# A change to a kernel

A Trainium2 kernel in raw Bass. Each change is traced through the code before it is run; then its result is given, and at the end why.

## The inputs

From the reference program:

~~~python
D_MODEL = 1024
BATCH = 1
SEQ = 256
DEPTH = 2
BLOCK = 128
NORM_EPS = 1e-6
SWA_WINDOW = 128
SWA_HEADS = 4
SWA_KV_HEADS = 2
SWA_HEAD_DIM = 64
CONV_WIDTH = 256
CONV_K = 3
MLA_HEADS = 4
MLA_Q_RANK = 256
MLA_KV_RANK = 128
MLA_NOPE_DIM = 64
MLA_ROPE_DIM = 32
MLA_V_DIM = 64
ROPE_THETA = 10000.0
SB_HEADS = 4
SB_HEAD_DIM = 64
GROUP_WIDTH = 256
N_GROUPS = 4
D_MIX = GROUP_WIDTH * N_GROUPS
A_Q = SWA_HEADS * SWA_HEAD_DIM
A_KV = SWA_KV_HEADS * SWA_HEAD_DIM
SB_W = SB_HEADS * SB_HEAD_DIM
IN_SIZES = (A_Q, A_KV, A_KV,
            CONV_WIDTH, CONV_WIDTH, CONV_WIDTH,
            MLA_Q_RANK, MLA_KV_RANK, MLA_ROPE_DIM,
            SB_W, SB_W, SB_W,
            D_MIX)
D_IN = int(sum(IN_SIZES))
SPLIT_IDX = [int(v) for v in np.cumsum(IN_SIZES)[:-1]]
N_META = 16
DN_HEADS = 4
DN_DK = 128
DN_DV = 128
DN_KEY = DN_HEADS * DN_DK
DN_VAL = DN_HEADS * DN_DV
CONV_W = 4
CHUNK = 64
SA_HEADS = 8
SA_DH = 64
SA_W = SA_HEADS * SA_DH
IDX_HEADS = 8
IDX_DH = 64
K_MAX = 256
def setup_inputs(seed=0):
    out = dict(first_inputs(seed))
    for name, value in second_inputs(seed + 1).items():
        if name != "x":
            out[name + "_2"] = value
    return out
def setup_inputs(seed=0):
    import zlib
    import numpy as np
    out = dict(_drawn_inputs(seed))
    spreads = {}
    factors = {'attn_sinks': 2.828,
     'conv_b': 4.582,
     'mla_q_norm': 2.947,
     'dn_norm_g_2': 8.0,
     'b_grp_2': 8.0,
     'b_rtr_2': 7.144}
    for name, (base, spread) in spreads.items():
        noise = np.random.default_rng([zlib.crc32(name.encode()), seed]).standard_normal(out[name].shape)
        drawn = base * np.exp(spread * noise) if base else spread * noise
        out[name] = __import__('jax').numpy.asarray(drawn.astype(out[name].dtype))
    for name, factor in factors.items():
        out[name] = (out[name] * factor).astype(out[name].dtype)
    return out
~~~

## The kernel

This version passes the check below. Parts that the changes do not touch are left out, as marked.

~~~python
from contextlib import ExitStack
import numpy as np
import concourse.bass as bass
# ... lines 4 to 9 stand in the diff
P = 128
D = 1024
KC = D // P
SEQ = 256
META = 16
T = SEQ + META
LAYERS = 2
COL = [0, META, META + P]
# ... lines 18 to 21 left out
ONCE = (9, 10)
LASTING = (11, 12)
ALL_SLOTS = 13
SLOT = 2048
CEN_AT, ONCE_AT, APART = 6464, 10336, 3136
MQ, MKV, MKR, SV, DV, SQ, SK, DQ, DK, CB, CC, CX, GATE = 0, 2, 3, 4, 5, 7, 9, 10, 12, 14, 16, 18, 20
# ... lines 28 to 41 left out
EXPERTS = 32
GROUPS = 4
D_EXP = 256
PAIRS = EXPERTS // 2
PER_GROUP = EXPERTS // GROUPS
PAIRS_A_GROUP = PER_GROUP // 2
GROUP_SLOTS = P
EXPERT_SLOTS = GROUP_SLOTS // 2
CROWD = GROUP_SLOTS
NO_ROW = 4096
SENT = GROUPS - 1
ITEMS_MIX2 = ITEMS_P2 + ITEMS_WO
PAIR_ITEMS = 6
ITEMS_MOE = PAIR_ITEMS * PAIRS
# ... lines 56 to 60 left out
    after = {3: [("latent_sums",)], 5: [("latent_q",)], 6: [("latent_k",)], 7: [("latent_v",), ("latent_rot",)],
             8: [("tokens",)], 9: [("scores", 0)], 10: [("scores", 1)], 11: [("turn", 0)], 12: [("weigh", 0), ("scores", 2)],
             13: [("turn", 1)], 14: [("weigh", 1), ("scores", 3)], 15: [("turn", 2), ("square", 0)], 16: [("weigh", 2), ("norm", 0)],
             17: [("turn", 3)], 18: [("weigh", 3), ("square", 1)], 19: [("norm", 1), ("stick_z",)],
             20: [("stick_soft",), ("conv", 0)], 21: [("conv", 1)], 22: [("stick_sums",)], 23: [("square", 2)],
             24: [("stick_probs",)], 25: [("stick_out",), ("norm", 2), ("square", 3)], 26: [("norm", 3)]}
# ... lines 67 to 152 left out
def diagonal(t):
    w = min(ROWS[t], HALF)
    return [slice(b, b + w) for b in range(0, ROWS[t], w)]
# ... lines 156 to 165 left out
    at = 0
# ... lines 167 to 174 left out
NP1 = _columns(P1, [("w_uq", 2 * 384), ("w_ukv", 512), ("g_post", D)])
NP2 = _columns(P2, [("br", 36), ("wr", KC * 36), ("ln1_g", D), ("ln1_b", D), ("ln2_g", D), ("ln2_b", D)])
NLEV = 6
HALF = P // 2
# ... lines 179 to 185 stand in the diff
    def put(name, a, rows=slice(None)):
        lo, hi = CONSTS[name]
        c[rows, lo:hi] = np.asarray(a, np.float32).reshape(-1, hi - lo)
    p, f = np.arange(P)[:, None], np.arange(P)[None, :]
    put("ident", p == f)
    put("ones", np.ones((P, P)))
    put("tri", p >= f)
    put("upper", np.where(f >= p, 0.0, NEG))
    put("strict", f > p)
    causal = np.where(f <= p, 0.0, NEG)
    put("swa_mask", np.concatenate([np.where(f > p, 0.0, NEG), causal], 1))
    put("mla_mask", np.concatenate([0.0 * causal, causal], 1))
    pc, fc = np.arange(P)[:, None] % HALF, np.arange(HALF)[None, :]
    put("ident_c", pc == fc)
    put("lev_u", (pc // 2 == fc // 2) & (pc % 2 < 1) & (fc % 2 >= 1))
# ... lines 201 to 204 left out
    put("lev_l", np.concatenate(lev, 1))
    rot = np.zeros((P, P))
# ... lines 207 to 210 left out
    put("rot", rot)
    r96 = np.zeros((P, 32))
# ... lines 213 to 215 left out
    put("rot96", r96)
    half = np.float32(10000.0) ** (-np.arange(16, dtype=np.float32) / np.float32(16))
    put("freq", np.tile(half, 8)[:, None])
    inv = np.float32(1.0) / (np.float32(10000.0) ** (np.arange(0, 64, 2, dtype=np.float32) / np.float32(64)))
    ang = (np.arange(T, dtype=np.float32)[:, None] * inv[None, :]).astype(np.float32)
    put("cos", np.tile(np.cos(ang).T, (4, 1)))
    put("sin", np.tile(np.sin(ang).T, (4, 1)))
    sel = np.zeros((P, 4 * P))
    selb = np.zeros((P, 4 * P))
    for h in range(4):
        sel[h, h * P:(h + 1) * P] = 1.0
        selb[32 + h, h * P:(h + 1) * P] = 1.0
    put("sel", sel)
    put("selb", selb)
    key = np.arange(T)[None, :]
# ... lines 231 to 240 stand in the diff
    return c
class Linked:
    def __init__(self, eng, own):
        self.eng, self.own, self.n = eng, own, {}
# ... lines 245 to 249 left out
def moe_order():
    order = [("up", 0, h, e) for h in range(2) for e in range(2)]
    for i in range(1, PAIRS + 1):
        if i < PAIRS:
# ... lines 254 to 256 left out
class Ring:
    def __init__(self):
        self.slot, self.landed, self.after = {}, {}, {}
        self.count, self.last = {}, {}
        mixers = 0
        for blk, n in ((1, ITEMS1), (2, ITEMS_MIX2)):
            for l in range(LAYERS):
# ... lines 264 to 266 left out
                if blk == 2:
                    own = [self.slot[2, l, i] for i in range(ITEMS_P2 - 2, ITEMS_MIX2)]
                    rest = [*range(SLOTS, SLOTS + MORE_SLOTS), *own[2:], *LASTING]
                    places = own[0:2] + list(ONCE) + rest
                    cycle = own[0:2] + list(ONCE[:1]) + rest
                    while len(places) < len(moe_order()):
                        places += cycle
                    for j, (kind, i, h, e) in enumerate(moe_order()):
                        if kind == "up":
                            freed = ("up_used", 2 * PAIRS * l + 2 * i + h + 1)
                        else:
                            freed = ("down_used", PAIRS * l + i + 1)
# ... lines 279 to 283 left out
        self.after[item] = self.last.get(slot)
        self.last[slot] = freed
def program(nc, A, out):
    with ExitStack() as ctx:
        def sb(name, *shape):
            return ctx.enter_context(nc.sbuf_tensor(name, [P, *shape], F32))
        layer_sems = []
        def sem(name):
            return ctx.enter_context(nc.semaphore(name))
# ... lines 293 to 295 left out
        ring = sb("ring", SLOTS, SLOT)
        projT = sb("projT", N2, T)
        res = sb("res", 3, D)
        hT = sb("hT", KC, T)
        prm = sb("prm", max(NP1, NP2))
        few = sb("few_now", NF)
        cst = sb("cst", NC_)
        cosT = sb("cosT", SEQ)[:, :]
# ... lines 304 to 311 stand in the diff
        comb_dram = nc.dram_tensor("comb_dram", (EXPERTS, T), F32, kind="Internal").ap()
        items = Ring()
        def more(at, *shape):
            n = int(np.prod(shape))
            v = arena[:, at:at + n]
            if len(shape) == 2:
                v = v.rearrange("p (a b) -> p a b", b=shape[1])
            if len(shape) == 3:
# ... lines 320 to 325 stand in the diff
        ident, ones, tri = const("ident"), const("ones"), const("tri")
        few_all = const("few")
        slot_in = [sem(f"slot_in{i}") for i in range(ALL_SLOTS)]
        ring_used = sem("ring_used")
# ... lines 330 to 347 left out
        rows_fetched = sem("rows_fetched")
# ... lines 349 to 377 left out
        names_2 = [
                 "gates_in", "gates_log_ready", "decay_sums_ready", "gate_rows_done", "gate_rows_copied",
# ... lines 380 to 385 left out
                 "state_step_done", "state_ready", "z_sigmoid_ready", "delta_squares",
                 "delta_rms_ready", "delta_gated", "rope_ready", "index_done",
                 "index_relu_ready", "index_summed"]
        names_3 = [
# ... lines 390 to 396 stand in the diff
                 "group_sums_copied", "experts_back", "group_tokens_ready",
                 ]
        in_place_of = {"all_turned": "pair_gathered", "all_cleared": "pair_sigmoid_ready", "all_stored": "pair_tokens_copied",
# ... lines 400 to 406 stand in the diff
        def s(n):
            return S[n]
        def place_of(slot):
            if slot < SLOTS:
                return ring[:, slot, :]
            if slot in ONCE:
                return arena[:, ONCE_AT + SLOT * (slot - ONCE[0]):ONCE_AT + SLOT * (slot - ONCE[0] + 1)]
            if slot == LASTING[0]:
                return prm[:, NP2 - 4 * D:NP2 - 2 * D]
            at = (NQ if slot == SLOTS + 2 else AQ) * T + (slot - SLOTS) % 2 * SLOT
            return projT.rearrange("p c t -> p (c t)")[:, at:at + SLOT]
# ... lines 418 to 430 left out
        block = ctx.enter_context(nc.Block())
# ... lines 432 to 465 left out
        def _(sp):
            freed_by = {"ring_used": ring_used, "up_used": up_used, "down_used": down_used}
            def load(item, src):
# ... lines 469 to 472 left out
                sp.dma_start(halves_of(slot), src if len(src.shape) == 3 else src.rearrange("p (f n) -> p f n", f=2))\
# ... lines 474 to 542 left out
        def blocks3(i, small_i, second=0):
            own = slice(256 * second, 256 * second + 256)
# ... lines 545 to 552 left out
        assert a3 <= 20 * T
# ... lines 554 to 564 left out
        upw, ad = more(ad, 2, SLOT)
        downw, ad = more(ad, SLOT)
        rtmp, _ = more(ONCE_AT + len(ONCE) * SLOT, T)
# ... lines 568 to 570 left out
        masks = [const("mla_mask")[:, P:2 * P], projT[:, NV + 2, :], projT[:, NV + 3, :]]
# ... lines 572 to 580 left out
        rstd = small[:, 0:4]
        ssum = small[:, 4:8]
        mx = small[:, 8:16]
        rsum = small[:, 16:24]
        sinkn = small[:, 24:32]
        eps6 = small[:, 32:33]
        eps5 = small[:, 33:34]
        nega = small[:, 34:35]
        lnm = small[:, 36:40]
        kdf = small[:, 120:132]
        neg_e = small[:, 48:60]
        max8 = small[:, 60:68]
        ssq = small[:, 68:72]
        wi = small[:, 72:96]
# ... lines 595 to 612 stand in the diff
        chosen_rows = [late_rows[:, 0], hT.rearrange("p k n -> p (k n)")[:, 0:D], late_rows[:, 1]]
        flag = ctx.enter_context(nc.sbuf_tensor("flag", [P, 1], I32))
        def branch(eng):
            eng.wait_ge(s("crowded_ready"), 1)
# ... lines 617 to 621 left out
        def bc(ap, n, axis):
            shape = list(ap.shape)
            shape.insert(axis, n)
            return ap.unsqueeze(axis).broadcast_to(shape)
# ... lines 626 to 631 left out
        def job_qk(job, h):
            t = job[1]
            first, nk, _ = job_keys(job)
            qc = slice(COL[t], COL[t] + ROWS[t])
            kcols = slice(first, first + nk)
            r = slice(64 * (h % 2), 64 * (h % 2) + 64)
            if job[0] == "swa":
                r = slice(64 * (h // 2), 64 * (h // 2) + 64)
# ... lines 640 to 656 left out
        def job_scores(job):
            rows, nk = ROWS[job[1]], job_keys(job)[1]
            return halves(0, nk)[0:rows]
# ... lines 660 to 686 left out
        def pe_turn(pe, jobs, j):
            job = jobs[j]
            rows = ROWS[job[1]]
            first, _, tiles = job_keys(job)
# ... lines 691 to 694 left out
            for kt in tiles:
                c0 = COL[kt] - first
                for h in range(4):
                    tr = pe.transpose(ps[0:ROWS[kt], turned_bank(job, kt), h * rows:(h + 1) * rows],
                                      sbuf[0:rows, j % 2, score_place(job, h), c0:c0 + ROWS[kt]], ident[0:rows, 0:rows])
            tr.then_inc(s("probs_turned"), 1)
        def pe_weigh(pe, jobs, j):
            job = jobs[j]
            rows = ROWS[job[1]]
# ... lines 704 to 715 left out
        def vec_mask(v, V, jobs, j):
            job = jobs[j]
            rows = ROWS[job[1]]
            _, nk, _ = job_keys(job)
# ... lines 720 to 732 left out
        def act_exp(a, L, jobs, j):
            job = jobs[j]
            rows = ROWS[job[1]]
            _, nk, _ = job_keys(job)
# ... lines 737 to 745 left out
        def vec_norm(v, V, jobs, j):
            job = jobs[j]
            rows = ROWS[job[1]]
            _, nk, _ = job_keys(job)
# ... lines 750 to 756 left out
        def act_turned(a, L, jobs, j):
            job = jobs[j]
            rows = ROWS[job[1]]
# ... lines 760 to 764 left out
        def act_out(a, L, jobs, j):
            job = jobs[j]
            rows = ROWS[job[1]]
# ... lines 768 to 784 left out
        def _(pe):
# ... lines 786 to 799 left out
            def head_turn(b, t, src):
                n = ROWS[t]
                banks = head_banks(b, t)
                for half in range(len(banks)):
# ... lines 804 to 813 left out
                    for k in range(KC // len(banks)):
                        c = 4 * half + k
                        tr = pe.transpose(ps[:, banks[half], n * k:n * k + n], src[0:n, c * P:(c + 1) * P], ident[0:n, 0:n])
                    tr.then_inc(head_turned, 1)
# ... lines 818 to 847 left out
            for k in range(KC):
                if k >= 4:
                    pe.wait_ge(head_act if k % 2 else head_vec, k // 2 - 1)
                for t in range(2):
                    tr = pe.transpose(ps[:, k % 4, t * P:(t + 1) * P], xn[:, t, k * P:(k + 1) * P], ident)
                tr.then_inc(head_turned, 1)
            for l in range(LAYERS):
# ... lines 855 to 861 left out
                for step in mixer_order_1():
# ... lines 863 to 898 left out
                    elif kind == "tokens":
                        pe.wait_ge(s("latent_v_copied"), 1)
                        pe.wait_ge(s("projection_copied"), DV + 2)
                        for t in range(2):
                            cs = slice(COL[t + 1], COL[t + 1] + P)
                            pe.transpose(ps[:, 4, t * P:(t + 1) * P], projT[:, SV, cs], ident)
                            for c in range(2):
                                tr = pe.transpose(ps[:, 0, (2 * t + c) * P:(2 * t + c + 1) * P], projT[:, DV + c, cs],
                                                  ident)
                        tr.then_inc(s("values_turned"), 1)
# ... lines 909 to 953 left out
            for l in range(LAYERS):
# ... lines 955 to 960 left out
                def router_turn(p, t):
                    n = ROWS[t]
                    for half in range(2):
# ... lines 964 to 970 left out
                        tr.then_inc(s("router_in_turned"), 1)
# ... lines 972 to 1010 left out
                for step in steps(l):
# ... lines 1012 to 1028 left out
                    elif kind == "gate_columns":
# ... lines 1030 to 1032 left out
                        tr.then_inc(s("gate_cols_done"), 1)
# ... lines 1034 to 1043 left out
                    elif kind == "tokens":
# ... lines 1045 to 1048 left out
                        tr.then_inc(s("seven_written"), 1)
# ... lines 1050 to 1091 left out
                    elif kind == "a_turn":
# ... lines 1093 to 1099 left out
                        if c < META_JOB:
                            for t in (1, 2):
                                for kt, (k0, kn) in enumerate(KEY_TILES[0:t + 1]):
                                    for h in range(2):
                                        b, at = (2 + t, (2 * kt + h) * P) if kt < 2 else (2, h * P)
                                        tr = pe.transpose(ps[0:kn, b, at:at + P], s2[:, t - 1, h, k0:k0 + kn], ident)
                        else:
                            for i in range(2 * HEAD_PAIRS):
                                tr = pe.transpose(ps[0:META, 3, META * i:META * (i + 1)], s0[0:META, i, :],
                                                  ident[0:META, 0:META])
                        tr.then_inc(s("probs_turned"), 1)
# ... lines 1111 to 1143 left out
                    if kind == "keys":
# ... lines 1145 to 1147 left out
                        for h in range(4):
                            tr = pe.transpose(ps[0:n, bx, h * P:(h + 1) * P], cv[:, h, cs], ident)
                        tr.then_inc(s("delta_keys_turned"), 1)
# ... lines 1151 to 1162 left out
                    elif kind == "values_in":
                        pe.wait_ge(s("conv_silu_ready"), 12)
                        for h in range(4):
                            tr = pe.transpose(ps[0:n, 7, h * P:(h + 1) * P], cv[:, 8 + h, cs], ident)
                        tr.then_inc(s("seven_written"), 1)
                    elif kind == "lower":
# ... lines 1169 to 1171 left out
                        for h in range(4):
                            for r in diagonal(t):
                                tr = pe.matmul(ps[r, by, h * w:(h + 1) * w], uT[t][r, h, r], ident[r, r], start=True, stop=True)
                        if t:
                            low, high = diagonal(t)
                            pe.wait_ge(s("delta_keys_copied"), upper_made["keys", t])
                            for h in range(4):
                                tr = pe.matmul(ps[high, bx, h * w:(h + 1) * w], uT[t][low, h, high], ident[low, low],
                                               start=True, stop=True)
                        tr.then_inc(s("lower_done"), 1)
                    elif kind == "level_p":
# ... lines 1183 to 1191 left out
                        for h in range(4):
                            if t and i == levels(t) - 1:
                                low, high = diagonal(t)
# ... lines 1195 to 1264 left out
                def turn_group(g):
                    if g:
                        pe.wait_ge(s("group_selected"), g + 1)
                        pe.wait_ge(s("pair_rows_copied"), 2 * (PAIRS_A_GROUP * g - 3))
                    if g == GROUPS - 1:
                        for t in tiles:
                            n = ROWS[t]
                            tr = pe.transpose(ps[:, 4, COL[t]:COL[t] + n], xsel[0:n, t, :], ident[0:n, 0:n])
                        tr.then_inc(s("group_turned"), 1)
# ... lines 1274 to 1281 left out
                    mm.then_inc(s("group_places_in"), 1)
# ... lines 1283 to 1286 left out
                for t in tiles:
                    for u in range(t0, t + 1):
                        m = ROWS[u]
                        mm = pe.matmul(ps[:, 7, 32 * t:32 * t + 32], const("strict" if u == t else "ones")[0:m, :],
# ... lines 1291 to 1299 left out
                def expert_all(i, e):
# ... lines 1301 to 1312 left out
                    for d in range(KC):
                        if d >= 4:
                            pe.wait_ge(s("all_summed"), n * KC + (d - 3 + KC))
# ... lines 1316 to 1319 left out
                    pe.wait_ge(s("all_summed"), n * KC + 2 * KC)
                def experts_all():
                    drain()
                    pe.wait_ge(s("all_lined"), 1)
                    for t in tiles:
                        tr = pe.transpose(ps[0:EXPERTS, 7, COL[t]:COL[t] + ROWS[t]], lg[0:ROWS[t], t, 320:352],
                                          ident[0:ROWS[t], 0:ROWS[t]])
                    tr.then_inc(s("all_turned"), 1)
                    pe.wait_ge(s("all_copied"), 1)
                    with pe.Fori(0, PAIRS) as i:
                        for e in range(2):
                            expert_all(i, e)
                    for t in norm_order(l):
                        for d in range(KC):
# ... lines 1334 to 1337 left out
                            tr = pe.matmul(o, yacc[:, d, COL[t]:COL[t] + ROWS[t]], ident, start=True, stop=True)
                            if d == KC - 1 or d == 3 and t == 2:
                                tr.then_inc(s("experts_back"), 1)
                def up_half(i, h):
                    w = [expert_in(pe, ("up", l, i, h, e)) for e in range(2)]
                    pe.wait_ge(s("pair_tokens_copied"), copies_of(i) - (h == 0))
                    if h == 0 and i:
                        pe.wait_ge(s("pair_hidden_ready"), i)
# ... lines 1346 to 1351 left out
                def turn(i):
                    pe.wait_ge(s("pair_hidden_ready"), i + 1)
                    for f in range(2):
                        tr = pe.transpose(ps[:, 1, P * f:P * (f + 1)], xh[:, P * f:P * (f + 1)], ident)
                    tr.then_inc(s("pair_hidden_turned"), 1)
                def down(i):
                    w = [expert_in(pe, ("down", l, i, 0, e)) for e in range(2)]
                    pe.wait_ge(s("pair_hidden_copied"), i + 1)
# ... lines 1360 to 1407 stand in the diff
                    if q == 0:
                        pe.wait_ge(s("pairs_turned_copied"), g + 1)
                        if g:
# ... lines 1411 to 1418 stand in the diff
                    gather_pair(0)
# ... lines 1420 to 1425 stand in the diff
                            add_up(i - 2)
                        if q == 1:
                            turn_pairs(g)
                        if q == 2 and g + 1 < GROUPS:
                            turn_group(g + 1)
                        up_half(i, 1)
                        if i % 2 and i + 1 < PAIRS:
# ... lines 1433 to 1437 left out
                        elif i % 2 and i + 1 < PAIRS:
                            gather_two(i + 1, 1)
                    def back(t):
                        for half in range(2):
                            pe.wait_ge(s("group_sums_copied"), 2 * (GROUPS - 1) + half + 1)
                            mm = pe.matmul(ps[0:ROWS[t], 2 * t + half, :], xselT[:, COL[t]:COL[t] + ROWS[t]],
# ... lines 1444 to 1446 left out
                    turn(PAIRS - 1)
                    add_up(PAIRS - 2)
                    down(PAIRS - 1)
                    add_up(PAIRS - 1)
                    back(1)
                    if t0 == 0:
                        for q in range(4):
                            mm = pe.matmul(ps[32 * q:32 * q + META, 0, 0:256], xselT[:, 0:META],
# ... lines 1455 to 1470 left out
        def _(a):
# ... lines 1472 to 1601 left out
            for l in range(LAYERS):
# ... lines 1603 to 1610 left out
                for step in steps(l):
# ... lines 1612 to 1620 left out
                    elif kind == "gates":
                        a.wait_ge(s("gates_in"), 1)
# ... lines 1623 to 1661 left out
                    elif kind == "lower":
# ... lines 1663 to 1668 left out
                        if t:
                            high = diagonal(t)[1]
# ... lines 1671 to 1712 left out
                    elif kind == "index":
                        _, t, q = step
# ... lines 1715 to 1762 left out
                for norm in range(2):
# ... lines 1764 to 1807 left out
                    def expert_all(i, e):
                        n = i * 2 + e
                        a.wait_ge(s("all_summed"), n * KC + KC)
# ... lines 1811 to 1820 left out
                    def experts_all():
                        a.wait_ge(s("all_copied"), 1)
                        a.wait_ge(rows_fetched, 16 * (GROUPS * l + 1))
# ... lines 1824 to 1829 left out
                    def tokens_in(i):
                        for half in range(2):
                            a.wait_ge(s("pair_gathered"), copies_of(i) - 1 + half)
# ... lines 1833 to 1840 left out
                    def turned_in():
                        a.wait_ge(s("group_turned"), 1)
                        a.activation(xselT[:, COL[t0]:T], ps[:, 4, COL[t0]:T], ACT.Copy)\
                            .then_inc(s("group_turned_copied"), 1)
                    def gate_sigmoid(i):
                        a.wait_ge(up_used, 2 * PAIRS * l + 2 * i + 2)
                        if i:
                            a.wait_ge(s("pair_hidden_ready"), i)
# ... lines 1849 to 1883 left out
        def _(v):
# ... lines 1885 to 2031 left out
            for l in range(LAYERS):
# ... lines 2033 to 2043 left out
                for step in steps(l):
# ... lines 2045 to 2051 left out
                        V(v.tensor_copy(gsm[64:72, :], projT[64:72, SM, :]), s("gates_in"))
# ... lines 2053 to 2110 left out
                    elif kind == "index":
                        _, t, q = step
                        nk = COL[t] + ROWS[t]
                        v.wait_ge(s("index_relu_ready"), 4 * (t - 1) + q + 1)
                        for h in range(2):
                            w = wi[:, 8 * t + 2 * q + h:8 * t + 2 * q + h + 1]
                            x = rl[:, 2 * (q % 2) + h, 0:nk]
                            if q == 0 and h == 0:
                                caus = const("caus" if t == 1 else "caus2")[:, 0:nk]
# ... lines 2120 to 2220 left out
                    elif kind == "level_q":
# ... lines 2222 to 2226 left out
                        if t and last:
                            low, high = diagonal(t)
# ... lines 2229 to 2295 left out
                desc = bc(const("desc"), nt, 1)
# ... lines 2297 to 2305 left out
                def select(g):
                    for t in tiles:
                        n = ROWS[t]
                        ins = v.tensor_scalar(xsel[0:n, t, :], const("slots")[0:n], lg[0:n, t, 384 + g:385 + g], None,
                                              ALU.is_equal)
                    ins.then_inc(s("group_selected"), 1)
                    v.wait_ge(s("group_selected"), g + 1)
# ... lines 2313 to 2320 left out
                for k in range(2):
# ... lines 2322 to 2325 left out
                    V(v.tensor_tensor(c(320, 32), c(320, 32), desc, ALU.mult))
# ... lines 2327 to 2335 left out
                V(v.tensor_tensor(c(99, 1), c(98, 1), c(96, 1), ALU.subtract), s("choices_ready"))
                V(v.tensor_reduce(mx[:, 1:2], lg[:, 2, 388:392], AX, ALU.max))
                codes = const("row_codes").rearrange("p (t r) -> p t r", r=2)[:, t0:, :]
                V(v.tensor_tensor(c(320, 32), c(352, 32), bc(codes[:, :, 0], 32, 2), ALU.mult))
# ... lines 2340 to 2356 left out
                V(v.scalar_tensor_tensor(out=mx[:, 0:1], in0=mx[:, 0:1], scalar=float(GROUP_SLOTS // EXPERT_SLOTS),
# ... lines 2358 to 2360 left out
                def expert_all(i, e):
# ... lines 2362 to 2375 left out
                    for d in range(KC):
                        v.wait_ge(s("all_down_done"), n * KC + (d + 1))
                        v.tensor_tensor(yacc[:, d, :], yacc[:, d, :], ps[:, 4 + d % 4, 0:T], ALU.add)\
                            .then_inc(s("all_summed"), 1)
                    v.wait_ge(s("all_summed"), n * KC + 2 * KC)
                def experts_all():
                    v.tensor_tensor(c(320, 32), c(132, 32), c(196, 32), ALU.add).then_inc(s("all_lined"), 1)
                    v.wait_ge(s("all_turned"), 1)
                    v.wait_ge(rows_fetched, 16 * (GROUPS * l + 1))
                    v.memset(yacc, 0.0).then_inc(s("all_cleared"), 1)
                    v.wait_ge(s("all_cleared"), 1)
                    v.tensor_copy(combT[0:EXPERTS], ps[0:EXPERTS, 7, 0:T]).then_inc(s("all_copied"), 1)
                    v.sem_inc(s("all_summed"), KC)
                    with v.Fori(0, PAIRS) as i:
# ... lines 2390 to 2393 left out
                    VA(v.tensor_scalar(group_tokens, const("slots")[:, 0:GROUPS], 0.0, float(NO_ROW), ALU.mult, ALU.add))
                    v.sem_inc(s("group_tokens_ready"), GROUPS - 1)
                    v.sem_inc(s("group_sums_copied"), 2 * SENT)
                    chosen_added(VA)
                VP = Linked(v, s("pair_vec_order"))
                def select_pairs(g):
                    v.wait_ge(s("group_places_in"), g + 1)
                    VP(v.tensor_copy(xplaces, ps[:, 5, 0:3 * PER_GROUP]))
                    v.tensor_tensor(psel, bc(const("slots")[:, 0:EXPERT_SLOTS], PER_GROUP, 1),
                                    bc(xplaces[:, 0:PER_GROUP], EXPERT_SLOTS, 2), ALU.is_equal)\
                        .then_inc(s("pairs_selected"), 1)
                    v.wait_ge(s("pairs_selected"), g + 1)
                    if g == 0:
                        return
# ... lines 2408 to 2432 stand in the diff
                        v.wait_ge(sums_sent, 16 * (SENT * l + g))
                    v.tensor_copy(xy[:, 0:512], ps[:, 6, :]).then_inc(s("group_sums_copied"), 1)
                def chosen_added(VC):
                    v.wait_ge(chosen_in, 16 * (3 * l + nt))
                    for t in norm_order(l):
                        n = ROWS[t]
# ... lines 2439 to 2446 stand in the diff
                            if g:
                                sums_in(g - 1)
# ... lines 2449 to 2461 stand in the diff
                select_pairs(0)
                crowded = branch(v)
                with v.If(crowded < 1):
# ... lines 2465 to 2480 left out
        def _(g):
# ... lines 2482 to 2498 left out
            def send(l, group):
                g.wait_ge(s("group_sums_copied"), 2 * group + 2)
                if group:
                    g.wait_ge(sums_sent, 16 * (SENT * l + group))
                elif l == 0:
                    g.wait_ge(zeros_out, 16 * LAYERS)
                g.indirect_dma_start(chosen[l], bass.IndirectOffsetOnAxis(ap=group_tokens[:, group:group + 1], axis=0),
                                     xy, None, bounds_check=T - 1, oob_is_err=False).then_inc(sums_sent, 16)
            for l in range(LAYERS):
                G = Linked(g, s("pool_order"))
                levl = const("lev_l").rearrange("p (i m) -> p i m", m=HALF)
                for step in order:
# ... lines 2511 to 2520 left out
                    if step[0] == "lower" and t:
                        low, high = diagonal(t)
                        G(g.memset(yF[t][high, :, low], 0.0))
                    G(g.tensor_tensor(lS[t][0:n], lT[t][0:n], bc(levl[0:n, i, 0:min(n, HALF)], 4, 1), ALU.mult),
# ... lines 2525 to 2531 left out
                for group in range(GROUPS):
                    g.wait_ge(s("group_tokens_ready"), group + 1)
                    if group == 0:
                        g.wait_ge(rows_stored, 16 * (3 * l + len(tiles_of(l))))
                    if GROUPS * l + group:
                        g.wait_ge(rows_fetched, 16 * (GROUPS * l + group))
                    g.indirect_dma_start(xrows, None, normed_rows,
                                         bass.IndirectOffsetOnAxis(ap=group_tokens[:, group:group + 1], axis=0),
                                         bounds_check=T - 1, oob_is_err=False).then_inc(rows_fetched, 16)
# ... lines 2541 to 2548 left out
def _ins(inputs):
# ... lines 2550 to 2571 left out
    def rows(v):
# ... lines 2573 to 2611 left out
~~~

## The check

Each version is built for the chip and then run in the instruction-level simulator with its race detector on. The run must end, and the outputs must be finite and agree with the reference within bounds. A version can fail by a data race, a semaphore race, a deadlock, NaN or inf, wrong values, a read of memory that it has not written, or a refusal by the build. The simulator fills memory that was never written with NaN and refuses most reads of bytes that still belong to an earlier tile. The race detector takes semaphore waits and drains, with what follows from them, as order. Queue order serves between TensorE's matmuls and transposes, except in the row-tile case below; on another engine it does not order a compute instruction's write after an earlier compute instruction's read, whatever the distance. It also counts as data races, when nothing orders them, two engines on one PSUM bank and 32-partition quadrant, reads included; two matmuls from different row tiles of one tiling mode into one bank and quadrant; and two Pool instructions in which different Q7 cores both read or both write the same 16 partitions, the cores being counted from each operand's start partition. A wait on an engine's compute instruction covers its earlier compute instructions. Most reads of SBUF or PSUM bytes last written under another tensor's name are refused, padding included.

## Change 1, to the kernel above

~~~diff
--- before.py
+++ after.py
@@ -4,6 +4,7 @@
 from concourse import mybir
 F32 = mybir.dt.float32
 I32 = mybir.dt.int32
+F32R = mybir.dt.float32r
 ALU = mybir.AluOpType
 ACT = mybir.ActivationFunctionType
 AX = mybir.AxisListType.X
@@ -179,7 +180,7 @@
 NC_ = _columns(CONSTS, [("ident", P), ("ones", P), ("freq", 1), ("few", 2 * LAYERS * NF), ("tri", P), ("upper", P), ("strict", P),
                         ("swa_mask", 2 * P), ("mla_mask", 2 * P), ("ident_c", HALF), ("lev_u", HALF), ("lev_l", NLEV * HALF),
                         ("rot", P), ("rot96", 32), ("cos", T), ("sin", T),
-                        ("sel", 4 * P), ("selb", 4 * P), ("caus", T), ("caus2", T), ("desc", 32), ("sel2", 2 * P),
+                        ("sel", 4 * P), ("selb", 4 * P), ("caus", T), ("caus2", T), ("desc", 32),
                         ("slots", GROUP_SLOTS), ("row_codes", 6)])
 def constants():
     c = np.zeros((P, NC_), np.float32)
@@ -231,10 +232,6 @@
     put("caus", np.where(key <= META + p, 0.0, NEG))
     put("caus2", np.where(key <= META + P + p, 0.0, NEG))
     put("desc", np.broadcast_to(np.arange(32, 0, -1), (P, 32)))
-    sel2 = np.zeros((P, 2 * P))
-    sel2[0, :P] = 1.0
-    sel2[1, P:] = 1.0
-    put("sel2", sel2)
     codes = [NO_ROW - (COL[t] + T * r + np.arange(P)) for t in range(3) for r in range(2)]
     put("row_codes", np.stack(codes, 1))
     put("slots", np.broadcast_to(np.arange(1, GROUP_SLOTS + 1), (P, GROUP_SLOTS)))
@@ -304,8 +301,11 @@
         sinT = sb("sinT", SEQ)[:, :]
         small = sb("small", 160)
         AR = 15136
+        arena_at = -(-nc.sbuf_base // 32) * 32
         arena = sb("arena", AR)
+        assert nc.sbuf_base == arena_at + 4 * AR
         posi = ctx.enter_context(nc.sbuf_tensor("posi", [P, SEQ], I32))
+        rows_high = ctx.enter_context(nc.sbuf_tensor("rows_high", [P, D], F32R))[:, :]
         ps = ctx.enter_context(nc.psum_tensor("ps", [P, 8, 512], F32))
         chosen = [nc.dram_tensor(f"chosen_{l}", (T, D), F32, kind="Internal").ap() for l in range(LAYERS)]
         normed_rows = nc.dram_tensor("normed_rows", (T, D), F32, kind="Internal").ap()
@@ -320,6 +320,10 @@
                 v = v.rearrange("p (a b c) -> p a b c", b=shape[1], c=shape[2])
             assert at + n <= AR, at + n
             return v, at + n
+        def halved(name, at, *shape):
+            return nc.alloc_sbuf_tensor_at(name, [P, *shape], F32R, offset=arena_at + 4 * at)
+        def whole(ap):
+            return ap.bitcast(F32)
         def const(name):
             lo, hi = CONSTS[name]
             return cst[:, lo:hi]
@@ -390,7 +394,8 @@
                  "router_order", "choice_order", "meta_copied", "router_in_turned", "router_in_copied", "choices_ready", "choice_exps_ready",
                  "routing_ready", "crowded_ready", "logits_done", "groups_chosen", "slots_counted",
                  "experts_chosen", "places_counted", "group_selected", "group_rows_done",
-                 "group_turned", "group_turned_copied", "group_places_in", "pairs_selected", "pairs_weighed",
+                 "group_turned", "group_turned_copied", "group_places_in", "pairs_selected", "pair_gates_done",
+                 "pair_gates_copied", "rows_split",
                  "pairs_turned", "pairs_turned_copied", "pair_gathered", "pair_tokens_copied", "pair_sigmoid_ready",
                  "pair_hidden_ready", "pair_hidden_turned", "pair_hidden_copied", "pair_down_done",
                  "pair_rows_copied", "pair_summed", "pair_act_order", "pair_vec_order",
@@ -400,7 +405,7 @@
                        "all_order": "pair_hidden_ready", "all_up_in": "pair_hidden_turned", "all_down_in": "pair_hidden_copied",
                        "all_up_done": "pair_down_done", "all_exps_ready": "pair_summed", "all_hidden_ready": "pairs_turned",
                        "all_down_done": "pairs_turned_copied", "all_added": "pair_act_order",
-                       "all_lined": "pairs_weighed", "all_copied": "group_turned", "all_summed": "group_turned_copied"}
+                       "all_lined": "pair_gates_done", "all_copied": "group_turned", "all_summed": "group_turned_copied"}
         S = {n: lsem(n) for n in names + names_2 + names_3}
         S |= {n: S[other] for n, other in zip(names_1, names_2)}
         S |= {n: S[other] for n, other in in_place_of.items()}
@@ -595,18 +600,23 @@
         elast = small[:, 96:108]
         ecol = small[:, 108:120]
         xy, ax = more(room, D)
-        xselT, ax = more(ax, T)
-        xsel, ax = more(ax, 3, P)
+        xselT = sb("xselT", T)[:, :]
+        xsel, _ = more(ONCE_AT + len(ONCE) * SLOT, 3, P)
         xrows, ax = more(ax, D)
+        rows_low = halved("rows_low", ax, D)[:, :]
+        ax += D
         xplaces, ax = more(ax, 3 * PER_GROUP)
-        psel, ax = more(ax, PER_GROUP, EXPERT_SLOTS)
-        pselw, ax = more(ax, PER_GROUP, EXPERT_SLOTS)
-        pselT, ax = more(ax, PAIRS_A_GROUP, P)
+        psel = halved("psel", ax, PER_GROUP, EXPERT_SLOTS)[:, :, :]
+        ax += PER_GROUP * EXPERT_SLOTS
+        pselT = halved("pselT", ax, PAIRS_A_GROUP, P)[:, :, :]
+        ax += PAIRS_A_GROUP * P
         xg, ax = more(ax, KC, 2, P)
         xe, ax = more(ax, 256)
         xh, ax = more(ax, 256)
         xhT, ax = more(ax, 2, P)
-        xo, ax = more(ax, 2, D)
+        xo = halved("xo", ax, 2, D)[:, :, :]
+        ax += 2 * D
+        slot_gates = small[:, 132:140].rearrange("p (b q) -> p b q", b=2)
         group_tokens = posi[:, 0:GROUPS]
         late_rows, al = more(AR - 2 * D, 2, D)
         assert ax <= ONCE_AT
@@ -1360,48 +1370,54 @@
                     if i:
                         pe.wait_ge(s("pair_rows_copied"), 2 * i)
                     if i % PAIRS_A_GROUP == 1 and i + PAIRS_A_GROUP < PAIRS:
-                        pe.wait_ge(s("pairs_selected"), i // PAIRS_A_GROUP + 2)
+                        gate_slots(i // PAIRS_A_GROUP + 1)
                     if i == PAIRS_A_GROUP * (GROUPS - 2) + 1:
                         pe.wait_ge(s("group_turned_copied"), 1)
                     for half in range(2):
+                        if half == 1 and (i == 0 or i % PAIRS_A_GROUP == 1 and i + PAIRS_A_GROUP < PAIRS):
+                            pe.wait_ge(s("pair_gates_copied"), 1 if i == 0 else i // PAIRS_A_GROUP + 2)
                         for f in range(2):
                             for e in range(2):
                                 mm = pe.matmul(ps[64 * e:64 * e + 64, 4 + half, :], xhT[:, f, 64 * e:64 * e + 64],
                                                w[e][:, f, 512 * half:512 * half + 512],
                                                start=(f == 0), stop=(f == 1))
                         mm.then_inc(s("pair_down_done"), 1)
-                def rows_ready(i):
-                    group = i // PAIRS_A_GROUP
-                    if i % PAIRS_A_GROUP:
-                        return
-                    pe.wait_ge(s("pairs_selected"), group + 1)
-                    pe.wait_ge(rows_fetched, 16 * (GROUPS * l + group + 1))
+                def gate_slots(g):
+                    pe.wait_ge(s("pairs_selected"), g + 1)
+                    for q in range(PAIRS_A_GROUP):
+                        mm = pe.matmul(ps[:, 5, 32 + PER_GROUP * q:32 + PER_GROUP * (q + 1)], whole(psel)[:, 2 * q:2 * q + 2, :],
+                                       xplaces[:, PER_GROUP:2 * PER_GROUP], start=True, stop=True)
+                    mm.then_inc(s("pair_gates_done"), 1)
                 def gather_pair(i):
                     q = i % PAIRS_A_GROUP
-                    rows_ready(i)
-                    if i:
+                    if i == 0:
+                        pe.wait_ge(s("pairs_selected"), 1)
+                        pe.wait_ge(rows_fetched, 16 * (GROUPS * l + 1))
+                    else:
                         pe.wait_ge(s("pair_tokens_copied"), copies_of(i - 1))
                     for k in range(KC):
                         mm = pe.matmul(ps[:, 2 + k // 4, (k % 4) * P:(k % 4 + 1) * P], xrows[:, k * P:(k + 1) * P],
-                                       psel[:, 2 * q:2 * q + 2, :], start=True, stop=True)
+                                       whole(psel)[:, 2 * q:2 * q + 2, :], start=True, stop=True)
                         if k % 4 == 3:
                             mm.then_inc(s("pair_gathered"), 1)
                 def gather_two(i, half):
                     q = i % PAIRS_A_GROUP
                     if half == 0:
-                        rows_ready(i)
+                        pe.wait_ge(s("pairs_selected"), i // PAIRS_A_GROUP + 1)
+                        pe.wait_ge(s("rows_split"), i // PAIRS_A_GROUP + 1)
                         if q == 2:
                             pe.wait_ge(s("pairs_turned_copied"), i // PAIRS_A_GROUP + 1)
                     pe.wait_ge(s("pair_tokens_copied"), copies_of(i - 1) + half)
                     for k in range(4):
-                        mm = pe.matmul(ps[:, 2 + k // 2, (k % 2) * 2 * P:(k % 2 + 1) * 2 * P],
-                                       xrows[:, (4 * half + k) * P:(4 * half + k + 1) * P], psel[:, 2 * q:2 * q + 4, :],
-                                       start=True, stop=True)
+                        c = slice((4 * half + k) * P, (4 * half + k + 1) * P)
+                        for part, rows in enumerate((rows_high, rows_low)):
+                            mm = pe.matmul(ps[:, 2 + k // 2, (k % 2) * 2 * P:(k % 2 + 1) * 2 * P], rows[:, c],
+                                           psel[:, 2 * q:2 * q + 4, :], start=(part == 0), stop=(part == 1))
                     mm.then_inc(s("pair_gathered"), 1)
                 def turn_pairs(g):
-                    pe.wait_ge(s("pairs_weighed"), g + 1)
+                    pe.wait_ge(s("pairs_selected"), g + 1)
                     for q in range(PAIRS_A_GROUP):
-                        tr = pe.transpose(ps[:, 2, P * q:P * (q + 1)], pselw[:, 2 * q:2 * q + 2, :], ident)
+                        tr = pe.transpose(ps[:, 2, P * q:P * (q + 1)], whole(psel)[:, 2 * q:2 * q + 2, :], ident)
                     tr.then_inc(s("pairs_turned"), 1)
                 def add_up(i):
                     g, q = i // PAIRS_A_GROUP, i % PAIRS_A_GROUP
@@ -1411,8 +1427,10 @@
                             pe.wait_ge(s("group_sums_copied"), 2 * g)
                     for half in range(2):
                         pe.wait_ge(s("pair_rows_copied"), 2 * i + half + 1)
-                        mm = pe.matmul(ps[:, 6 + half, :], pselT[:, q, :], xo[:, i % 2, 512 * half:512 * half + 512],
-                                       start=(q == 0), stop=(q == PAIRS_A_GROUP - 1))
+                        for part in range(2):
+                            mm = pe.matmul(ps[:, 6 + half, :], pselT[:, q, :],
+                                           xo[:, part, 512 * half:512 * half + 512], start=(q == 0 and part == 0),
+                                           stop=(q == PAIRS_A_GROUP - 1 and part == 1))
                         if q == PAIRS_A_GROUP - 1:
                             mm.then_inc(s("pair_summed"), 1)
                 def experts_grouped():
@@ -1420,6 +1438,8 @@
                     for i in range(PAIRS):
                         g, q = i // PAIRS_A_GROUP, i % PAIRS_A_GROUP
                         up_half(i, 0)
+                        if i == 0:
+                            gate_slots(0)
                         if i:
                             turn(i - 1)
                         if i > 1:
@@ -2408,25 +2428,36 @@
                     VP(v.tensor_reduce(mx[:, 0:1], xplaces[:, 2 * PER_GROUP:3 * PER_GROUP], AX, ALU.add))
                     VP(v.tensor_scalar(group_tokens[:, g:g + 1], mx[:, 0:1], -0.5, float(NO_ROW - T // 2), ALU.mult, ALU.add),
                        s("group_tokens_ready"))
-                def weigh_pairs(g):
-                    v.wait_ge(s("pairs_selected"), g + 1)
-                    v.tensor_tensor(pselw, psel, bc(xplaces[:, PER_GROUP:2 * PER_GROUP], EXPERT_SLOTS, 2), ALU.mult)\
-                        .then_inc(s("pairs_weighed"), 1)
+                def gates_in(g):
+                    v.wait_ge(s("pair_gates_done"), g + 1)
+                    for e in range(2):
+                        r = slice(64 * e, 64 * e + 64)
+                        mine = ps[r, 5, 32 + e:32 + e + (PER_GROUP + 2) * (PAIRS_A_GROUP - 1) + 1:PER_GROUP + 2]
+                        VP(v.tensor_copy(slot_gates[r, g % 2, :], mine), s("pair_gates_copied") if e else None)
+                def split_rows(g):
+                    v.wait_ge(rows_fetched, 16 * (GROUPS * l + g + 1))
+                    if g == 0:
+                        v.wait_ge(s("pair_gathered"), 4)
+                    VP(v.tensor_copy(rows_high, xrows))
+                    v.tensor_tensor(rows_low, xrows, rows_high, ALU.subtract).then_inc(s("rows_split"), 1)
                 def pairs_in(g):
                     v.wait_ge(s("pairs_turned"), g + 1)
                     v.tensor_copy(pselT.rearrange("p q n -> p (q n)"), ps[:, 2, :])\
                         .then_inc(s("pairs_turned_copied"), 1)
                 def hidden(i):
                     v.wait_ge(s("pair_sigmoid_ready"), i + 1)
+                    g, q = i // PAIRS_A_GROUP, i % PAIRS_A_GROUP
                     VP(v.tensor_tensor(xh, xe, ps[:, 0, 0:256], ALU.mult))
-                    v.tensor_tensor(xh, xh, ps[:, 0, 256:512], ALU.mult).then_inc(s("pair_hidden_ready"), 1)
+                    v.scalar_tensor_tensor(out=xh, in0=xh, scalar=slot_gates[:, g % 2, q:q + 1], in1=ps[:, 0, 256:512],
+                                           op0=ALU.mult, op1=ALU.mult).then_inc(s("pair_hidden_ready"), 1)
                 def rows_out(i):
                     for half in range(2):
                         v.wait_ge(s("pair_down_done"), 2 * i + half + 1)
                         if half == 1:
                             v.sem_inc(down_used, 1)
-                        x = xo[:, i % 2, 512 * half:512 * half + 512]
-                        v.tensor_copy(x, ps[:, 4 + half, :]).then_inc(s("pair_rows_copied"), 1)
+                        high, low = (xo[:, part, 512 * half:512 * half + 512] for part in range(2))
+                        VP(v.tensor_copy(high, ps[:, 4 + half, :]))
+                        v.tensor_tensor(low, ps[:, 4 + half, :], high, ALU.subtract).then_inc(s("pair_rows_copied"), 1)
                 def sums_in(g):
                     v.wait_ge(s("pair_summed"), 2 * g + 1)
                     if SENT * l + g:
@@ -2439,8 +2470,8 @@
                         VC(v.scalar_tensor_tensor(out=res[0:n, t, :], in0=res[0:n, t, :], scalar=ALPHA,
                                                   in1=chosen_rows[t][0:n], op0=ALU.mult, op1=ALU.add))
                 def experts_grouped():
-                    weigh_pairs(0)
                     select(1)
+                    gates_in(0)
                     for i in range(PAIRS):
                         g, q = i // PAIRS_A_GROUP, i % PAIRS_A_GROUP
                         if q == 1:
@@ -2449,13 +2480,16 @@
                             pairs_in(g)
                         if q == 2 and g + 1 < GROUPS:
                             select_pairs(g + 1)
+                            gates_in(g + 1)
+                        if q == 3 and g + 1 < GROUPS:
+                            split_rows(g + 1)
                         hidden(i)
+                        if i == 0:
+                            split_rows(0)
                         if i:
                             rows_out(i - 1)
-                        if q == 2 and g + 1 < GROUPS:
-                            weigh_pairs(g + 1)
-                            if g + 2 < GROUPS:
-                                select(g + 2)
+                        if q == 2 and g + 2 < GROUPS:
+                            select(g + 2)
                     chosen_added(VP)
                     rows_out(PAIRS - 1)
                     sums_in(GROUPS - 1)
~~~

### Trace

1. The hunks, in order.
- `F32R` is defined.
- `sel2` leaves `CONSTS` and `constants()`; later columns of `cst` shift.
- `arena_at` and an assert record the arena's byte address; new tensor `rows_high` [P, 1024] in F32R.
- `halved` allocates a named F32R tensor at `arena_at + 4 * at`, over the arena's bytes; `whole` bitcasts to F32.
- `pairs_weighed` gives way to `pair_gates_done`, `pair_gates_copied`, `rows_split`; `all_lined` aliases `pair_gates_done`.
- Layout: `xselT` gets its own tensor, `xsel` moves to `ONCE_AT + 2 * SLOT`, `rows_low`, `psel`, `pselT`, `xo` become `halved` tensors, `slot_gates` is `small[:, 132:140]`.
- TensorE: `down` calls `gate_slots` (bank 5, columns 32 to 63) and waits on `pair_gates_copied`; `gather_two` and `add_up` run high and low F32R matmuls; `turn_pairs` reads `psel`.
- VectorE: `weigh_pairs` is replaced by `gates_in` and `split_rows`; `hidden` applies the gate; `rows_out` writes both parts of `xo`; the loop order changes.

2. Placement. `xsel` spans arena elements 14432 to 14815, inside `AR` = 15136. `late_rows` spans 13088 to 15135, so `late_rows[:, 1]` (14112 onward) overlaps `xsel`, and `rtmp` starts at 14432 too. The DMA that fills `chosen_rows` and the users of `rtmp` are left out. `slot_gates` follows `kdf` (120:132) and ends below 160. Net growth is 4096 + 1088 − 1024 = 4160 bytes per partition; the total cannot be formed.

3. Names. Is a `halved` tensor read before it is written under its own name? `psel` is written whole by `select_pairs`, 8 × 64 columns, and read after `pairs_selected`. `pselT` is written whole by `pairs_in`, read after `pairs_turned_copied`. `rows_low` and `rows_high` are written in `split_rows`, read after `rows_split`. `xo` is written half by half in `rows_out`, each half read after its count. Later reads of these bytes as `arena` in the next layer are left out.

4. Operands. The F32R matmuls pair F32R with F32R and write 128 partitions, 256 or 512 columns. `whole(psel)` pairs with F32 operands. Each `gather_two` accumulation closes (`part` 1) before the next `start` in the same bank, which clears bits and leaves data. The Trainium skill does not say which F32R operands a VectorE instruction may take.

5. Gate values. `gate_slots` writes 128 partitions × 8 columns at 32 + 8q. Partition 64e + s belongs to expert 2q + e, whose gate is in column 32 + 8q + 2q + e = 32 + e + 10q. The slice `32 + e : 63 + e : 10` yields 32 + e, 42 + e, 52 + e, 62 + e, which agrees.

6. Is there a cycle around the gates? TensorE at i = 0 runs `up_half(0, 0)`, `gate_slots(0)`; VectorE `gates_in(0)` needs only that. For group 1, `down(1)` calls `gate_slots(1)`, which waits `pairs_selected` ≥ 2, raised at VectorE trip 2. `gates_in(1)` follows there, before `hidden(2)`. `down(1)` needs `pair_hidden_copied` ≥ 2 and `pair_rows_copied` ≥ 2, from `hidden(1)` and `rows_out(0)` in trip 1. Half 1 waits `pair_gates_copied` ≥ 2, raised by `gates_in(1)`. For i = 9 the count is 4, the last; i = 13 fails `i + 4 < 16` and skips. `split_rows(0)` waits `pair_gathered` ≥ 4 after `hidden(0)`, met by `gather_pair(0)` and a second gather whose call is left out.

7. Bank 5. `gates_in(g)` reads it after `pair_gates_done`, and half 1 of `down` writes it after `pair_gates_copied`, raised on the e = 1 copy and covering the e = 0 copy. `gate_slots(1)` writes after `pair_rows_copied` ≥ 2, so the reads of `rows_out(0)` are done. Half 0 writes bank 4 while VectorE reads bank 5: separate banks.

8. The double buffer of `xo` is gone. Before, `rows_out(i)` wrote `xo[:, i % 2]`; now every pair writes `xo[:, 0]` and `xo[:, 1]`, and `add_up(i)` reads both. Does `rows_out(i)` overwrite what `add_up(i - 1)` still reads? `rows_out(i)` waits `pair_down_done` ≥ 2i + 1. In TensorE trip i + 1 the order is `up_half(i + 1, 0)`, `turn(i)`, `add_up(i - 1)`, `up_half(i + 1, 1)`, then lines left out.

9. Where is `down(i)`? The tail runs `turn(15)`, `add_up(14)`, `down(15)`, `add_up(15)`, so trip 15 must hold `down(14)`, and the printed part of the trip up to `up_half(i, 1)` has none. `down(i)` therefore comes late in trip i + 1, after `add_up(i - 1)`. The Trainium skill, page "PSUM — Partial Sum Buffer", states that matmuls start and complete in program order. A wait on `down(i)` covers the reads of `add_up(i - 1)`. The tail keeps that order, so one buffer suffices.

10. `rows_high` and `rows_low` against `gather_two`. `split_rows(1)` runs in VectorE trip 3, after `hidden(2)`. Group 0's `gather_two(2, 0)` and `gather_two(2, 1)` precede pair 2's up matmuls, which precede `pair_sigmoid_ready` ≥ 3, waited on in `hidden(2)`. Group 1 is overwritten by `split_rows(2)` in trip 7, after `hidden(6)`, likewise behind `gather_two(6, 1)`.

11. `xrows` against the next fetch. The Pool DMA for group g + 1 waits `group_tokens_ready` ≥ g + 2, raised in `select_pairs(g + 1)` by a `VP` instruction in trip 4g + 2. `split_rows(g)` was issued in trip 0 or 4g − 1, earlier on VectorE, so the wait covers both of its reads. The subtract reads `rows_high` behind the `VP` copy, used as in `hidden`; the body of `Linked` is left out.

12. `psel` after the loss of `pairs_weighed`. `select_pairs(1)` rewrites it in trip 2. `turn_pairs(0)` is covered by `pairs_turned` ≥ 1 in `pairs_in(0)`, and `gate_slots(0)` by `gates_in(0)`. `gather_two(2, 1)` also reads it; the new write waits `group_places_in` ≥ 2 from `turn_group(1)`, issued in TensorE trip 2, after trip 1's `gather_two(2, 1)`. `xplaces`, read by `gate_slots(1)`, is rewritten in trip 6, after `gates_in(1)` waited for it.

13. `slot_gates`. `gates_in(2)` rewrites index 0 in trip 6; its last reader is `hidden(3)`. `hidden(4)` waits `pair_sigmoid_ready` ≥ 5, behind ScalarE's wait on `pair_hidden_ready` ≥ 4, which closes it. `hidden(0)` reads its scalar behind the `VP` chain. In the crowded branch `all_lined` is the only user of `pair_gates_done`.

14. Weighing. No printed line yields a race, a cycle or a wrong index. The riskiest new access is the rewrite of the single `xo`, closed by `v.wait_ge(s("pair_down_done"), 2 * i + half + 1)` with `add_up(i - 1)` ahead of `down(i)`. Open points remain: the 4160 added bytes, the overlap of `xsel` with `late_rows`, arena reads after the `halved` writes, and the build's treatment of F32R. The forecast is a pass.

Verdict before the run: it passes the check (chance of passing: 60 in 100).

### Result

The version passed the check. It also gave the right result on a Trainium2 chip.

## Why change 1 passed

A near version read memory that it had not written, or went out of bounds:

~~~text
RuntimeError: Attempt to read data for sbuf tensor arena (id: 16) accessed memory that's potentially conflicting with
  - psel_r_596 (line 324, 
~~~

From that version to this one:

~~~diff
--- before.py
+++ after.py
@@ -323,4 +323,6 @@
         def halved(name, at, *shape):
             return nc.alloc_sbuf_tensor_at(name, [P, *shape], F32R, offset=arena_at + 4 * at)
+        def whole(ap):
+            return ap.bitcast(F32)
         def const(name):
             lo, hi = CONSTS[name]
@@ -599,11 +601,12 @@
         ecol = small[:, 108:120]
         xy, ax = more(room, D)
-        xselT, ax = more(ax, T)
-        xsel, ax = more(ax, 3, P)
+        xselT = sb("xselT", T)[:, :]
+        xsel, _ = more(ONCE_AT + len(ONCE) * SLOT, 3, P)
+        xrows, ax = more(ax, D)
         rows_low = halved("rows_low", ax, D)[:, :]
-        xrows, ax = more(ax, D)
+        ax += D
         xplaces, ax = more(ax, 3 * PER_GROUP)
-        psel_r = halved("psel_r", ax, PER_GROUP, EXPERT_SLOTS)[:, :, :]
-        psel, ax = more(ax, PER_GROUP, EXPERT_SLOTS)
+        psel = halved("psel", ax, PER_GROUP, EXPERT_SLOTS)[:, :, :]
+        ax += PER_GROUP * EXPERT_SLOTS
         pselT = halved("pselT", ax, PAIRS_A_GROUP, P)[:, :, :]
         ax += PAIRS_A_GROUP * P
@@ -1383,5 +1386,5 @@
                     pe.wait_ge(s("pairs_selected"), g + 1)
                     for q in range(PAIRS_A_GROUP):
-                        mm = pe.matmul(ps[:, 5, 32 + PER_GROUP * q:32 + PER_GROUP * (q + 1)], psel[:, 2 * q:2 * q + 2, :],
+                        mm = pe.matmul(ps[:, 5, 32 + PER_GROUP * q:32 + PER_GROUP * (q + 1)], whole(psel)[:, 2 * q:2 * q + 2, :],
                                        xplaces[:, PER_GROUP:2 * PER_GROUP], start=True, stop=True)
                     mm.then_inc(s("pair_gates_done"), 1)
@@ -1395,5 +1398,5 @@
                     for k in range(KC):
                         mm = pe.matmul(ps[:, 2 + k // 4, (k % 4) * P:(k % 4 + 1) * P], xrows[:, k * P:(k + 1) * P],
-                                       psel[:, 2 * q:2 * q + 2, :], start=True, stop=True)
+                                       whole(psel)[:, 2 * q:2 * q + 2, :], start=True, stop=True)
                         if k % 4 == 3:
                             mm.then_inc(s("pair_gathered"), 1)
@@ -1410,10 +1413,10 @@
                         for part, rows in enumerate((rows_high, rows_low)):
                             mm = pe.matmul(ps[:, 2 + k // 2, (k % 2) * 2 * P:(k % 2 + 1) * 2 * P], rows[:, c],
-                                           psel_r[:, 2 * q:2 * q + 4, :], start=(part == 0), stop=(part == 1))
+                                           psel[:, 2 * q:2 * q + 4, :], start=(part == 0), stop=(part == 1))
                     mm.then_inc(s("pair_gathered"), 1)
                 def turn_pairs(g):
                     pe.wait_ge(s("pairs_selected"), g + 1)
                     for q in range(PAIRS_A_GROUP):
-                        tr = pe.transpose(ps[:, 2, P * q:P * (q + 1)], psel[:, 2 * q:2 * q + 2, :], ident)
+                        tr = pe.transpose(ps[:, 2, P * q:P * (q + 1)], whole(psel)[:, 2 * q:2 * q + 2, :], ident)
                     tr.then_inc(s("pairs_turned"), 1)
                 def add_up(i):
@@ -2417,5 +2420,5 @@
                     v.wait_ge(s("group_places_in"), g + 1)
                     VP(v.tensor_copy(xplaces, ps[:, 5, 0:3 * PER_GROUP]))
-                    v.tensor_tensor(psel_r, bc(const("slots")[:, 0:EXPERT_SLOTS], PER_GROUP, 1),
+                    v.tensor_tensor(psel, bc(const("slots")[:, 0:EXPERT_SLOTS], PER_GROUP, 1),
                                     bc(xplaces[:, 0:PER_GROUP], EXPERT_SLOTS, 2), ALU.is_equal)\
                         .then_inc(s("pairs_selected"), 1)
~~~

The place most exposed is `psel`, which must be F32R for `gather_two` and F32 for three other TensorE readers. The check refuses most reads of bytes last written under another tensor's name. That rule comes from the check and shows in the message.

The near version laid two names over the same 512 elements: `psel_r = halved("psel_r", ax, ...)` did not advance `ax`, and `psel, ax = more(ax, ...)` was a view of `arena` at that offset. `select_pairs` wrote `psel_r`, while `gate_slots`, `gather_pair` and `turn_pairs` read `psel`. The message shows this pair of names: a read of `arena` conflicting with `psel_r_596`. It does not name the reader; `gather_pair(0)` is likely, being the first of the three in TensorE order.

This version keeps one tensor, `psel = halved("psel", ...)`, followed by `ax += PER_GROUP * EXPERT_SLOTS`. The F32 readers use `whole(psel)`, where `ap.bitcast(F32)` changes the dtype of the access and keeps the tensor. `rows_low` was also separated from `xrows` by moving `xrows, ax = more(ax, D)` ahead of it; in the near version both began at the same `ax`, a second overlap that the message does not report.

Whether the near version would give wrong values on a chip is not run.

The trace in hindsight. The forecast was right. Step 3 decided it by checking that each `halved` tensor is written under its own name before its first read; it left unsaid that `whole(psel)` keeps that name for the F32 readers. Step 14 ranked `xo` riskiest, while the near run points to `psel`.

Step 9 inferred the place of `down(i)` from left-out lines. Steps 6, 10 and 12 rested on the partly omitted gather calls, steps 11 and 13 on the unseen body of `Linked`.

The result settles the open doubts for this run: the 4160 added bytes fit, the build accepts the F32R operands, and neither the overlap of `xsel` with `late_rows` nor later `arena` reads were refused.

To carry over. When a change places a separately named tensor over an arena's bytes to obtain another dtype, list every reader of those bytes and check that each uses the name of the last writer, through a bitcast where the dtype differs. Check also that the offset advances past each such tensor, so that no live arena view starts at the same place.
